# A change to a kernel

A Trainium2 kernel in raw Bass. Each change is traced through the code before it is run; then its result is given, and at the end why.

## The inputs

From the reference program:

~~~python
D_MODEL = 2048
BATCH = 1
SEQ = 256
DEPTH = 1
MLA_HEADS = 8
MLA_NOPE = 128
MLA_ROPE = 64
MLA_V = 128
KV_RANK = 512
ROPE_THETA = 10000.0
MLA_WIDTH = MLA_HEADS * MLA_V
DIFF_HEADS = 8
DIFF_QK = 64
DIFF_V = 2 * DIFF_QK
DIFF_WIDTH = DIFF_HEADS * DIFF_V
Q_BLOCK = 128
EPS = 1e-6
NEG_INF = -1e30
SPLITS = (
    MLA_HEADS * (MLA_NOPE + MLA_ROPE),
    KV_RANK,
    MLA_ROPE,
    DIFF_HEADS * 2 * DIFF_QK,
    DIFF_HEADS * 2 * DIFF_QK,
    DIFF_WIDTH,
    MLA_WIDTH,
    DIFF_WIDTH,
    D_MODEL,
    D_MODEL,
)
IN_WIDTH = sum(SPLITS)
kernel_name = "hybrid_mla_diffattn_gated_block"
_drawn_inputs = setup_inputs
def setup_inputs(seed: int = 0) -> dict:
    key = jax.random.key(seed)
    ks = jax.random.split(key, 20)
    f32 = jnp.float32
    def w(k, shape, fan_in, mult=1.0):
        return jax.random.normal(k, shape, f32) * (mult * fan_in ** -0.5)
    def gain(k, shape):
        return 1.0 + 0.02 * jax.random.normal(k, shape, f32)
    x = jax.random.normal(ks[0], (BATCH, SEQ, D_MODEL), f32)
    c = jax.random.normal(ks[1], (BATCH, D_MODEL), f32)
    positions = jnp.broadcast_to(jnp.arange(SEQ, dtype=jnp.int32)[None, :], (BATCH, SEQ))
    return {
        "x": x,
        "c": c,
        "positions": positions,
        "w_ada": w(ks[2], (DEPTH, D_MODEL, 3 * D_MODEL), D_MODEL, 0.2),
        "b_ada": 0.01 * jax.random.normal(ks[3], (DEPTH, 3 * D_MODEL), f32),
        "g_pre": gain(ks[4], (DEPTH, D_MODEL)),
        "w_in": w(ks[5], (DEPTH, D_MODEL, IN_WIDTH), D_MODEL),
        "g_kv": gain(ks[6], (DEPTH, KV_RANK)),
        "w_ukv": w(ks[7], (DEPTH, KV_RANK, MLA_HEADS * (MLA_NOPE + MLA_V)), KV_RANK),
        "lambda_q1": 0.1 * jax.random.normal(ks[8], (DEPTH, DIFF_QK), f32),
        "lambda_k1": 0.1 * jax.random.normal(ks[9], (DEPTH, DIFF_QK), f32),
        "lambda_q2": 0.1 * jax.random.normal(ks[10], (DEPTH, DIFF_QK), f32),
        "lambda_k2": 0.1 * jax.random.normal(ks[11], (DEPTH, DIFF_QK), f32),
        "g_subln": gain(ks[12], (DEPTH, DIFF_V)),
        "w_o_mla": w(ks[13], (DEPTH, MLA_WIDTH, D_MODEL), MLA_WIDTH),
        "w_o_diff": w(ks[14], (DEPTH, DIFF_WIDTH, D_MODEL), DIFF_WIDTH),
        "w_out": w(ks[15], (DEPTH, D_MODEL, D_MODEL), D_MODEL),
        "g_post": gain(ks[16], (DEPTH, D_MODEL)),
    }
def setup_inputs(seed=0):
    import zlib
    import numpy as np
    out = dict(_drawn_inputs(seed))
    spreads = {}
    factors = {'b_ada': 4.638,
     'g_pre': 8.0,
     'g_kv': 8.0,
     'lambda_q1': 3.606,
     'lambda_k1': 193.784,
     'lambda_q2': 200.0,
     'g_subln': 143.095,
     'g_post': 80.458,
     'lambda_k2': 3.066}
    for name, (base, spread) in spreads.items():
        noise = np.random.default_rng([zlib.crc32(name.encode()), seed]).standard_normal(out[name].shape)
        drawn = base * np.exp(spread * noise) if base else spread * noise
        out[name] = __import__('jax').numpy.asarray(drawn.astype(out[name].dtype))
    for name, factor in factors.items():
        out[name] = (out[name] * factor).astype(out[name].dtype)
    return out
~~~

## The kernel

This version passes the check below. Parts that the changes do not touch are left out, as marked.

~~~python
from contextlib import ExitStack
import math
import concourse.bass as bass
from concourse import mybir
F32 = mybir.dt.float32
F32R = mybir.dt.float32r
BF16 = mybir.dt.bfloat16
I32 = mybir.dt.int32
ALU = mybir.AluOpType
ACT = mybir.ActivationFunctionType
AX_X = mybir.AxisListType.X
P = 128
D = 2048
SEQ = 256
TOK = SEQ // P
KT = D // P
CH = 512
HEADS = 8
NOPE = 128
ROPE = 64
HALF = ROPE // 2
QH = NOPE + ROPE
# ... lines 23 to 28 left out
LAMBDA_INIT = 0.8 - 0.6 * math.exp(-0.3 * 0)
SLOPES = [2.0 ** (-8.0 * (h + 1) / HEADS) for h in range(HEADS)]
ROPE_FREQ = [10000.0 ** (-i / HALF) for i in range(HALF)]
RING = 4
ADA_RING = 8
PIECE = 1024
KEYS = P + SEQ
C_Q, C_CKV, C_KR = 0, 1536, 2048
C_QD, C_KD, C_VD, C_GM, C_GD, C_MM, C_MD = 2112, 3136, 4160, 5184, 6208, 7232, 9280
V_SHIFT, V_SCALE, V_GPRE, V_C, V_GKV, V_GSUB = 0, 16, 32, 48, 64, 68
NVEC = 69
SQ_SCALE, SQ_CLAMP, SQ_LIMIT = 2.0 ** -40, 2.0 ** 25, 2.0 ** (128 - 80)
# ... lines 41 to 65 left out
EARLY_PAIRS = {}
for _, job, pairs in VISITS:
# ... lines 68 to 71 left out
def hybrid_block(nc, x, c, positions, w_ada, b_ada, g_pre, w_in, g_kv, w_ukv,
# ... lines 73 to 94 left out
    for a, (kind, n) in enumerate(make_jobs(), start=3):
        done = EARLY_PAIRS.get((kind, n), 0)
# ... lines 97 to 101 left out
    NP = len(pieces)
    first_piece = lambda kind, n: start[acc_of[kind, n]]
# ... lines 104 to 116 left out
    pe_after = {p: [] for p in range(-1, NP)}
    act_after = {p: [] for p in range(-1, NP)}
    dve_after = {p: [] for p in range(-1, NP)}
    with ExitStack() as ctx:
        KB = 1024
# ... lines 122 to 125 left out
        def sb(name, shape, dt, offset=None):
            size = 4 if dt != BF16 else 2
            for s in shape[1:]:
                size *= s
            if offset is None:
                offset = room((size + 31) // 32 * 32)
            return nc.alloc_sbuf_tensor_at(name, shape, dt, offset=offset)
# ... lines 133 to 138 stand in the diff
        w_hi, w_lo = w_both[:, :, 0, :], w_both[:, :, 1, :]
        kr_slot = lambda p: w_both[:, p % RING, :, :].rearrange("p c n -> p (c n)")
        kr_half = lambda p, c: kr_slot(p).rearrange("p (t c n) -> p t c n", c=2, n=ROPE)[:, :, c, :]
        kr_raw_piece = lambda p: w_raw[:, p % RING, :].rearrange("p (t n) -> p t n", n=ROPE)
        r_h_hi, r_h_lo, r_o_hi, r_o_lo = room(16 * KB), room(16 * KB), room(16 * KB), room(16 * KB)
        r_a, r_b, r_c = room(32 * KB), room(24 * KB), room(16 * KB)
# ... lines 145 to 148 left out
        o_hi = sb("o_hi", [P, KT, SEQ], F32R, r_o_hi)
        o_lo = sb("o_lo", [P, KT, SEQ], F32R, r_o_lo)
# ... lines 151 to 172 left out
        gate_ring = sb("gate_ring", [P, 2, PIECE], F32, r_a + 24 * KB)
        q_tok = sb("q_tok", [P, TOK, HEADS * QH], F32, r_b)
        qr_tok = sb("qr_tok", [P, TOK, HEADS, ROPE], F32, r_b + 12 * KB)
        lam_in = sb("lam_in", [P, 4, DQK], F32, r_b + 20 * KB)
        angle = sb("angle", [P, 5, TOK * HALF], F32, r_b + 22 * KB)
        lam_prod = sb("lam_prod", [P, 2, DQK], F32, r_b + 23 * KB + 256)
        qdT = sb("qdT", [P, HEADS, SEQ], F32, r_b)
        kdT = sb("kdT", [P, HEADS, SEQ], F32, r_b + 8 * KB)
        v_diff = sb("v_diff", [P, TOK, HEADS * P], F32, r_b + 16 * KB)
        ada_rings = [sb("ada_ring", [P, ADA_RING // 2, 2, 2, 2 * P], F32, r_c),
                     sb("ada_ring2", [P, ADA_RING // 2, 2, 2, 2 * P], F32, r_b)]
        silu_gate = sb("silu_gate", [P, 2, TOK, D // 2], F32, r_c)
        bias_gain = sb("bias_gain", [P, 2, CH], F32, r_c + 4 * KB)
        m_hi = sb("m_hi", [P, KT, SEQ], F32R, r_b)
        m_lo = sb("m_lo", [P, KT, SEQ], F32R, r_b + 16 * KB)
        stage = sb("stage", [P, TOK, CH], F32)
        tmp = sb("tmp", [P, CH], F32)
        ada_acc = sb("ada_acc", [P, 2, CH], F32)
        r_p = room(2 * 2 * KEYS * 4 + KEYS * 4 + TOK * P * 4)
        probs = sb("probs", [P, 2, 2, KEYS], F32, r_p)
        probsT = sb("probsT", [P, KEYS], F32, r_p + 4 * KEYS * 4)
        o_gated = sb("o_gated", [P, TOK, P], F32, r_p + 5 * KEYS * 4)
# ... lines 195 to 209 left out
        gain_tmp = sb("gain_tmp", [P, 2], F32)
        mod_sums = sb("mod_sums", [P, 4], F32)
        NR = 3 + HEADS
        R_X, R_CKV, R_HEAD, R_Y = 0, 1, 2, 2 + HEADS
        sumsq = sb("sumsq", [P, NR, TOK], F32)
        variance = sb("variance", [P, NR, TOK], F32)
        rstd = sb("rstd", [P, NR, TOK], F32)
        power = sb("power", [P, TOK], F32)
        in_range = sb("in_range", [P, TOK], F32)
        y_sq = sb("y_sq", [P, TOK, 4], F32)
        maxes = sb("maxes", [P, 2, 4], F32)
        neg_max = sb("neg_max", [P, 2, 4], F32)
        sums = sb("sums", [P, 2, 4], F32)
# ... lines 223 to 229 stand in the diff
            return ctx.enter_context(nc.semaphore(name))
        raw_in = [sem(f"raw_in{i}") for i in range(RING)]
        ada_in = [sem(f"ada_in{i}") for i in range(ADA_RING)]
        gate_in = [sem(f"gate_in{i}") for i in range(2)]
# ... lines 234 to 238 left out
        x_sq, rstd_ready, diag_ready = sem("x_sq"), sem("rstd_ready"), sem("diag_ready")
# ... lines 240 to 242 left out
        ada_used, ada_turned, ada_read, mod_ready = (
            sem("ada_used"), sem("ada_turned"), sem("ada_read"), sem("mod_ready"))
# ... lines 245 to 253 left out
        weights_ready = sem("weights_ready")
        pT_made, pT_copied = sem("pT_made"), sem("pT_copied")
        pv_done, head_sq, o_gated_ready = sem("pv_done"), sem("head_sq"), sem("o_gated_ready")
        oT_made, o_hi_ready, o_lo_ready = sem("oT_made"), sem("o_hi_ready"), sem("o_lo_ready")
        sig_ready, merged_ready = sem("sig_ready"), sem("merged_ready")
        mT_made, m_hi_ready, m_lo_ready = sem("mT_made"), sem("m_hi_ready"), sem("m_lo_ready")
        gate_used, gate_acc_ready, gate_summed, gg_ready, bias_in = (
            sem("gate_used"), sem("gate_acc_ready"), sem("gate_summed"), sem("gg_ready"), sem("bias_in"))
        x_again_in, out_ready, out_done = (
            sem("x_again_in"), sem("out_ready"), sem("out_done"))
        y_made = sem("y_made")
# ... lines 265 to 278 stand in the diff
        by_act = [a for a in range(3 + len(make_jobs())) if a not in by_dve]
        def dve_reads(kind, n):
            return by_dve.index(acc_of[kind, n]) + 1
        def wait_acc_read(eng, a):
# ... lines 283 to 285 left out
                eng.wait_ge(yg_ready, TOK * (pieces[start[a]][2] + 1))
            else:
# ... lines 288 to 295 stand in the diff
            return 4 + g % 4 if g < G_KN else 5
        ada_before = {}
        for j in range(KT // 2 - 1):
            own = first_part[j]
            for q in range(KT // 2):
                place = 1 + q // 2 if j == 0 else q * (len(own) - 1) // (KT // 2)
                ada_before.setdefault(own[place], []).append((j + 1, q))
        sum_before = {first_part[j][-1]: j + 1 for j in range(KT // 2 - 1)}
        sums_until = lambda p: 1 + sum(place <= p for place in sum_before)
        h_after = {0: 0} | {place + 2: j for place, j in sum_before.items()}
        first_use = {}
        for p in range(PH1):
# ... lines 308 to 314 stand in the diff
        @block.sync
        def _(sp):
            for t in range(TOK):
                sp.dma_start(x_tok[:, t, :], x[0, t * P:(t + 1) * P, :]).then_inc(x_in[t], 16)
            def load_ada(j, q):
                n = j * (KT // 2) + q
                if n >= ADA_RING:
                    sp.wait_ge(ada_used, n - ADA_RING + 1)
                for s in range(2):
                    col = s * D + j * 2 * P
                    sp.dma_start(ada_slot(n)[:, :, s, :],
                                 w_ada[0, 2 * q * P:2 * (q + 1) * P, col:col + 2 * P]
                                 .rearrange("(t p) n -> p t n", p=P)).then_inc(ada_in[n % ADA_RING], 16)
            def load_gate(n, i):
# ... lines 329 to 335 stand in the diff
                sp.dma_start(gate_ring[:, k % 2, :].rearrange("p (t n) -> p t n", t=2),
                             w_ada[0, 2 * i * P:2 * (i + 1) * P, col:col + CH]
                             .rearrange("(t p) n -> p t n", p=P)).then_inc(gate_in[k % 2], 16)
            def load_bias_gain(n):
                if n == 0:
                    sp.wait_ge(o_gated_ready, HEADS)
                else:
                    sp.wait_ge(gg_ready, n)
                sp.dma_start(bias_gain[:, 0, :], b_ada[0, 2 * D + n * CH:2 * D + (n + 1) * CH]
                             .partition_broadcast(P)).then_inc(bias_in, 16)
                sp.dma_start(bias_gain[:, 1, :], g_post[0, n * CH:(n + 1) * CH]
                             .partition_broadcast(P)).then_inc(bias_in, 16)
            def load_piece(p, kind, n, i):
                if p >= RING:
                    sp.wait_ge(lo_done, p - RING + 1)
                dst = w_raw[:, p % RING, :]
                dst = dst.rearrange("p (t n) -> p t n", n=ROPE if kind == "kr" else CH)
                sp.dma_start(dst, piece_source(kind, n, i)).then_inc(raw_in[p % RING], 16)
# ... lines 354 to 357 left out
            for p, (a, kind, n, i, first, last) in enumerate(pieces):
# ... lines 359 to 362 left out
                if p == 40:
                    with nc.allow_non_contiguous_dma(reason="256 positions, once"):
                        sp.dma_start(pos_q[:, :], positions[0, :].rearrange("(t p) -> p t", p=P)).then_inc(pos_in, 16)
                if p == 41:
                    sp.dma_start(pos_row[:, :], positions[0, :].partition_broadcast(P)).then_inc(pos_row_in, 16)
                if 42 <= p < 46:
                    v = (lambda_q1, lambda_k1, lambda_q2, lambda_k2)[p - 42]
                    sp.dma_start(lam_in[:, p - 42, :], v[0, :].partition_broadcast(P)).then_inc(lam_ld, 16)
# ... lines 371 to 374 left out
                if kind == "wout" and n == 0 and i == 0:
                    sp.wait_ge(piece_used, last_piece("md", 3) + 1)
                    for t in range(TOK):
                        sp.dma_start(x_again[:, t, :], x[0, t * P:(t + 1) * P, :]).then_inc(x_again_in, 16)
            for k, (t, part) in enumerate(OUT_PARTS):
                sp.wait_ge(out_ready, k + 1)
                sp.dma_start(out[0, t * P:(t + 1) * P, part], yg[:, t, part]).then_inc(out_done, 16)
            sp.wait_ge(out_done, 16 * len(OUT_PARTS))
        @block.gpsimd
        def _(pool):
# ... lines 385 to 396 left out
            def inverse_root(k, need, count, width):
                pool.wait_ge(need, count)
                nc.gpsimd.tensor_scalar(variance[:, k, :], sumsq[:, k, :], 1.0 / width, EPS,
                                        ALU.mult, ALU.add).then_inc(var_ready, 1)
                pool.wait_ge(var_ready, k)
                nc.gpsimd.tensor_tensor(rstd[:, k, :], variance[:, k, :], power[:, :], ALU.pow).then_inc(rstd_ready, 1)
            pool.wait_ge(pool_step, 2)
            for t in range(TOK):
                pool.wait_ge(x_sq, t + 1)
                nc.gpsimd.tensor_scalar(variance[:, R_X, t:t + 1], sumsq[:, R_X, t:t + 1], 1.0 / D, EPS,
                                        ALU.mult, ALU.add).then_inc(x_var, 1)
# ... lines 408 to 416 left out
                                    fill=NEG_INF / MLA_SCALE, base=0, pattern=[[-1, P]],
                                    channel_multiplier=1).then_inc(consts, 1)
# ... lines 419 to 434 stand in the diff
                pool.wait_ge(head_sq, h + 1)
                nc.gpsimd.tensor_scalar(in_range[:, :], sumsq[:, k, :], SQ_LIMIT, SQ_SCALE, ALU.is_lt, ALU.mult)
                nc.gpsimd.tensor_scalar(variance[:, k, :], sumsq[:, k, :], 1.0 / P, EPS * SQ_SCALE ** 2,
                                        ALU.mult, ALU.add).then_inc(var_ready, 1)
# ... lines 439 to 459 stand in the diff
                                        ALU.mult, ALU.add).then_inc(var_ready, 1)
                pool.wait_ge(var_ready, R_Y + t)
                nc.gpsimd.tensor_tensor(rstd[:, R_Y, t:t + 1], variance[:, R_Y, t:t + 1], power[:, 0:1],
# ... lines 463 to 465 left out
            def run(eng):
                eng.wait_ge(tr_made, g + 1)
                act.copy(dst, ps[:, group_bank(g), 0:dst_size(dst)]).then_inc(tr_copied, 1)
# ... lines 469 to 480 left out
            def run(eng):
                eng.wait_ge(piece_used, end[a] + 1)
                body(eng, banks(a)).then_inc(acc_read_act, 1)
# ... lines 484 to 500 left out
            def run(eng):
                if n == 0:
                    eng.wait_ge(early_read, len(VISITS))
                    eng.wait_ge(ada_used, (KT // 2) ** 2)
                else:
                    eng.wait_ge(acc_read_dve, dve_reads("gate", n))
                act.activation(silu_gate[:, n // 2, :, n % 2 * CH:(n % 2 + 1) * CH], gate_part_sum[:, n, :, :],
                               ACT.Silu).then_inc(silu_ready, 1)
# ... lines 509 to 513 left out
            def run(eng):
                eng.wait_ge(piece_used, visit_end[v] + 1)
                act.copy(part_sum(VISITS[v][1]), ps[:, 6:8, :]).then_inc(early_read, 1)
# ... lines 517 to 547 left out
        def act_ckv_hi(eng):
# ... lines 549 to 556 left out
            act.copy(ckv_signal[:, 0:1], cols[:, 0:1]).then_inc(tr_copied, 2)
        ckv_signal = sb("ckv_signal", [P, 1], F32)
        def act_exps(m):
            def run(eng):
                if m == 0:
                    eng.wait_ge(lam_dots, 1)
                    act.activation(lam_exp[:, :], lam_dot[:, :], ACT.Exp).then_inc(lam_exps, 1)
# ... lines 564 to 580 left out
        def act_copy_probs(m):
            def run(eng):
                eng.wait_ge(pT_made, m + 1)
                if m >= 1:
                    eng.wait_ge(pv_done, m)
                act.copy(probsT[:, :], ps[:, 6, 0:KEYS]).then_inc(pT_copied, 1)
            return run
        def act_o_hi(m):
            def run(eng):
                eng.wait_ge(oT_made, m + 1)
                scale = 1.0 if m < HEADS else cols[:, NVEC:NVEC + 1]
                act.activation(o_hi[:, m, :], ps[:, 7, SEQ:2 * SEQ], ACT.Copy, scale=scale).then_inc(o_hi_ready, 1)
            return run
        def act_m_hi(n):
            def run(eng):
                eng.wait_ge(mT_made, n + 1)
                act.copy(m_hi[:, 4 * n:4 * n + 4, :], ps[:, 4:6, :]).then_inc(m_hi_ready, 1)
# ... lines 598 to 682 left out
        def _(eng):
# ... lines 684 to 739 left out
        def link(eng, ins):
            steps[0] += 1
            ins.then_inc(dve_step, 1)
            eng.wait_ge(dve_step, steps[0])
        def dve_rope(t, src, dst, heads):
            def run(eng):
                c_ = cos[:, t:t + 1, :].to_broadcast([P, heads, HALF])
                s_ = sin[:, t:t + 1, :].to_broadcast([P, heads, HALF])
                a, b = rot_a[:, 0:heads, :], rot_b[:, 0:heads, :]
                x1, x2 = src[:, :, 0:HALF], src[:, :, HALF:ROPE]
                dve.tensor_tensor(a, x1, c_, ALU.mult)
                link(eng, dve.tensor_tensor(b, x2, s_, ALU.mult))
                link(eng, dve.tensor_tensor(dst[:, :, 0:HALF], a, b, ALU.subtract))
                dve.tensor_tensor(a, x2, c_, ALU.mult)
                link(eng, dve.tensor_tensor(b, x1, s_, ALU.mult))
                link(eng, dve.tensor_tensor(dst[:, :, HALF:ROPE], a, b, ALU.add))
            return run
        def q_rope(t):
            def run(eng):
                if t == 0:
                    eng.wait_ge(acc_read_act, 3)
                    eng.wait_ge(cossin_ready, 1)
                src = q_tok[:, t, :].rearrange("p (h d) -> p h d", d=QH)[:, :, NOPE:QH]
                dve_rope(t, src, qr_tok[:, t, :, :], HEADS)(eng)
            return run
        def join_kr(eng):
            eng.wait_ge(kr_turned, 1)
            parts = ps[:, 7, 0:TOK * P].rearrange("p (t c n) -> p t c n", t=TOK, c=2)
            dve.tensor_copy(kr_tok[:, :, :], parts[:, :, 1, :]).then_inc(kr_split, 1)
            eng.wait_ge(kr_split, 1)
            dve.tensor_tensor(kr_tok[:, :, :], kr_tok[:, :, :], parts[:, :, 0, :], ALU.add).then_inc(kr_ready, 1)
# ... lines 771 to 782 left out
        def scale_ckv(eng):
            eng.wait_ge(rstd_ready, R_CKV)
# ... lines 785 to 787 left out
        def dve_ckv_lo(eng):
# ... lines 789 to 798 left out
            dve.memset(gain_tmp[:, 0:1], 0.0).then_inc(ckv_lo, 2)
        def mla_max(h):
            def run(eng):
                eng.wait_ge(scores_ready, h + 1)
                diagonal = ps[:, 4, 0:2 * SEQ].rearrange("p (b n) -> p b n", b=2)[:, :, 0:P]
                link(eng, dve.tensor_tensor(diagonal, diagonal, causal[:, :].unsqueeze(1).to_broadcast([P, 2, P]), ALU.add))
                dve.reduce_max(maxes[:, h % 2, 0:1], ps[:, 4, 0:P], AX_X)
                link(eng, dve.reduce_max(maxes[:, h % 2, 1:2], ps[:, 4, P:KEYS], AX_X))
                if h >= 2:
                    eng.wait_ge(exps_done, h - 1)
                dve.tensor_scalar(neg_max[:, h % 2, 0:2], maxes[:, h % 2, 0:2], -MLA_SCALE, None,
                                  ALU.mult).then_inc(max_ready, 1)
            return run
        def add_early(v):
            def run(eng):
                job = VISITS[v][1]
                before = max(w for w in range(v) if VISITS[w][1] == job)
                eng.wait_ge(piece_used, visit_end[v] + 1)
                eng.wait_ge(early_read, before + 1)
                if job[0] == "ckv":
                    eng.wait_ge(h_lo_ready, KT // 2)
                dst = stage[:, :, :] if job[0] == "ckv" else part_sum(job)
                dve.tensor_tensor(dst, part_sum(job), ps[:, 6:8, :], ALU.add).then_inc(early_read, 1)
            return run
        def add_late(job):
            def run(eng):
                a = acc_of[job]
                eng.wait_ge(piece_used, end[a] + 1)
                eng.wait_ge(early_read, len(VISITS))
                part = part_sum(job)
                dst = part if job[0] == "gate" else v_diff[:, :, job[1] * CH:(job[1] + 1) * CH]
                dve.tensor_tensor(dst, part, ps[:, banks(a):banks(a) + TOK, :], ALU.add).then_inc(acc_read_dve, 1)
            return run
        def mla_out(h):
            def run(eng):
                eng.wait_ge(pv_done, h + 1)
                link(eng, dve.reciprocal(recip[:, h % 2, 0:2], sums[:, h % 2, 0:2]))
                if h == 0:
                    eng.wait_ge(silu_ready, 4)
                if h >= 1:
                    eng.wait_ge(oT_made, h)
                for t in range(TOK):
                    ins = dve.scalar_tensor_tensor(
                        out=o_gated[:, t, :], in0=ps[:, 7, t * P:(t + 1) * P], scalar=recip[:, h % 2, t:t + 1],
                        in1=silu_gate[:, 0, t, h * P:(h + 1) * P], op0=ALU.mult, op1=ALU.mult)
                ins.then_inc(o_gated_ready, 1)
            return run
        def dve_o_lo(m):
# ... lines 847 to 857 stand in the diff
            def run(eng):
                if m % 2 == h % 2 and m >= 2:
                    eng.wait_ge(pT_made, m - 1)
                eng.wait_ge(scores_ready, m + 1)
                dst = probs[:, m % 2, :, :]
# ... lines 863 to 866 left out
                link(eng, dve.tensor_reduce(maxes[:, m % 2, 2:4], dst[:, :, P:KEYS], AX_X, ALU.max))
# ... lines 868 to 870 left out
        def diff_weights(h):
            m = HEADS + h
# ... lines 873 to 896 stand in the diff
                                                   in1=part, op0=ALU.max, op1=ALU.mult,
                                                   accum_out=sumsq[:, R_HEAD + h, t:t + 1])
                ins.then_inc(head_sq, 1)
            return run
        def diff_out(h):
            def run(eng):
                eng.wait_ge(rstd_ready, R_HEAD + h)
                eng.wait_ge(oT_made, HEADS + h)
                for t in range(TOK):
                    ins = dve.scalar_tensor_tensor(
                        out=o_gated[:, t, :], in0=ps[:, 7, t * P:(t + 1) * P], scalar=rstd[:, R_HEAD + h, t:t + 1],
                        in1=silu_gate[:, 1, t, h * P:(h + 1) * P], op0=ALU.mult, op1=ALU.mult)
                ins.then_inc(o_gated_ready, 1)
            return run
        def merge_mla(n):
            def run(eng):
                a = acc_of["wom", n]
                eng.wait_ge(piece_used, end[a] + 1)
                eng.wait_ge(acc_read_act, by_act.index(acc_of["mm", n]) + 1)
                for t in range(TOK):
                    ins = dve.tensor_tensor(merged[:, t, n * CH:(n + 1) * CH], ps[:, banks(a) + t, :],
                                            stage[:, t, :], ALU.mult)
                ins.then_inc(acc_read_dve, 1)
            return run
        def merge_diff(n):
            def run(eng):
                a = acc_of["wod", n]
                eng.wait_ge(piece_used, end[a] + 1)
                eng.wait_ge(acc_read_act, by_act.index(acc_of["md", n]) + 1)
                for t in range(TOK):
                    link(eng, dve.tensor_tensor(stage[:, t, :], ps[:, banks(a) + t, :], stage[:, t, :], ALU.mult))
                    part = merged[:, t, n * CH:(n + 1) * CH]
                    link(eng, dve.tensor_tensor(part, part, stage[:, t, :], ALU.add))
                dve.memset(gain_tmp[:, 0:1], 0.0).then_inc(acc_read_dve, 1)
            return run
        def dve_m_lo(n):
            def run(eng):
                eng.wait_ge(m_hi_ready, n + 1)
                dve.tensor_tensor(m_lo[:, 4 * n:4 * n + 4, :].rearrange("p (b k) s -> p b (k s)", b=2), ps[:, 4:6, :],
                                  m_hi[:, 4 * n:4 * n + 4, :].rearrange("p (b k) s -> p b (k s)", b=2).bitcast(F32),
                                  ALU.subtract).then_inc(m_lo_ready, 1)
            return run
        def add_rows(eng, acc, src, cc, fresh, last, signal):
            if fresh:
                ins = dve.tensor_scalar(acc, src, cc, None, ALU.mult)
            else:
                eng.wait_ge(*last)
                ins = dve.scalar_tensor_tensor(out=acc, in0=src, scalar=cc, in1=acc, op0=ALU.mult, op1=ALU.add)
            ins.then_inc(signal, 1)
        def gate_part(k):
            def run(eng):
                n, i = k // (KT // 2), k % (KT // 2)
                eng.wait_ge(gate_in[k % 2], 16 * (k // 2 + 1))
                if i == 0 and n >= 1:
# ... lines 951 to 963 stand in the diff
            def run(eng):
                eng.wait_ge(gate_summed, n + 1)
                eng.wait_ge(bias_in, 32 * (n + 1))
                link(eng, dve.tensor_tensor(tmp[:, :], ps[:, 6, :], bias_gain[:, 0, :], ALU.add))
                dve.tensor_tensor(post_gain[:, n * CH:(n + 1) * CH], tmp[:, :], bias_gain[:, 1, :],
                                  ALU.mult).then_inc(gg_ready, 1)
                eng.wait_ge(gg_ready, n + 1)
            return run
        def y_gain(n, tiles):
            def run(eng):
# ... lines 974 to 977 left out
                for t in tiles:
# ... lines 979 to 982 left out
                    if n == 3:
                        dve.tensor_reduce(sumsq[:, R_Y, t:t + 1], y_sq[:, t, :], AX_X, ALU.add).then_inc(y_sums, 1)
# ... lines 985 to 997 left out
        dve_after[PH1 + 6].append(q_rope(1))
        dve_after[PH1 + 7].append(kr_rope)
        dve_after[group_at[G_CKV][1]].append(dve_ckv_lo)
        for h in range(HEADS):
            s, t, v, g = mla_at[h]
            dve_after[s + 4].append(mla_max(h))
# ... lines 1004 to 1014 stand in the diff
            dve_after[merge_at[n] + 4].append(dve_m_lo(n))
            dve_after[gate_end[n] + 1].append(join_gate(n))
            dve_after[gate_sum_at[n] + 4].append(gate_finish(n))
        for n in range(3):
            dve_after[min(last_piece("wout", n) + 3, NP - 1)].append(y_gain(n, range(TOK)))
        for p, parts in gate_parts_at.items():
# ... lines 1021 to 1023 left out
        def _(eng):
            def ada_part(j, q):
                n = j * (KT // 2) + q
                if q == 0 and j >= 2:
                    eng.wait_ge(ada_turned, j - 1)
                eng.wait_ge(ada_in[n % ADA_RING], 32 * (n // ADA_RING + 1))
                acc = acc_of_group(j)
                for t, done in ((1, ada_odd), (0, ada_used)):
                    row = ada_slot(n)[:, t, :, :].rearrange("p s n -> p (s n)")
                    cc = cols[:, V_C + 2 * q + t:V_C + 2 * q + t + 1]
                    add_rows(eng, acc[:, t, :], row, cc, q == 0, (done, n), done)
            def make_h_lo(j):
# ... lines 1036 to 1043 left out
                dve.tensor_tensor(h_lo[:, 2 * j:2 * j + 2, :].rearrange("p k s -> p (k s)"), stage[:, 0, :],
                                  h_hi[:, 2 * j:2 * j + 2, :].rearrange("p k s -> p (k s)").bitcast(F32),
                                  ALU.subtract).then_inc(h_lo_ready, 1)
            def angles():
# ... lines 1048 to 1073 left out
                dve.memset(gain_tmp[:, 0:1], 0.0).then_inc(angles_ready, 1)
            def mix_products():
# ... lines 1076 to 1078 left out
                dve.tensor_reduce(lam_dot[:, :], lam_prod[:, :, :], AX_X, ALU.add).then_inc(lam_dots, 1)
            def distances():
# ... lines 1081 to 1083 left out
                for lo, t, n in ((0, 0, P), (P, 1, SEQ)):
                    d_, n_ = dist[:, lo:lo + n], tmp[:, SEQ:SEQ + n]
                    link(eng, dve.tensor_scalar(d_, tmp[:, 0:n], pos_qf[:, t:t + 1], None, ALU.subtract))
                    link(eng, dve.tensor_scalar(n_, d_, -1.0, None, ALU.mult))
                    link(eng, dve.tensor_tensor(d_, d_, n_, ALU.max))
                for lo in (0, SEQ):
# ... lines 1090 to 1097 stand in the diff
            eng.wait_ge(cols_T, 1)
            dve.tensor_copy(cols[:, 0:NVEC], ps[:, 7, 0:NVEC]).then_inc(cols_ready, 1)
            eng.wait_ge(cols_ready, 1)
            dve.tensor_scalar(cols[:, NVEC:NVEC + 1], cols[:, V_GSUB:V_GSUB + 1], 1.0 - LAMBDA_INIT, None, ALU.mult)
            dve.scalar_tensor_tensor(out=cols[:, V_SCALE:V_SCALE + KT], in0=cols[:, V_SCALE:V_SCALE + KT], scalar=1.0,
                                     in1=cols[:, V_GPRE:V_GPRE + KT], op0=ALU.add,
# ... lines 1104 to 1115 left out
            for p, (a, kind, n, i, first, last) in enumerate(pieces):
# ... lines 1117 to 1119 left out
                if kind == "kr":
                    dve.tensor_tensor(kr_half(p, 1), kr_raw_piece(p), kr_half(p, 0).bitcast(F32),
                                      ALU.subtract).then_inc(lo_done, 1)
                else:
                    dve.tensor_tensor(w_lo[:, p % RING, :], w_raw[:, p % RING, :],
                                      w_hi[:, p % RING, :].bitcast(F32), ALU.subtract).then_inc(lo_done, 1)
# ... lines 1126 to 1138 left out
            for t in range(TOK):
# ... lines 1140 to 1142 left out
                for tile, part in OUT_PARTS:
                    if tile == t:
                        dve.scalar_tensor_tensor(out=yg[:, t, part], in0=yg[:, t, part], scalar=rstd[:, R_Y, t:t + 1],
                                                 in1=x_again[:, t, part], op0=ALU.mult,
                                                 op1=ALU.add).then_inc(out_ready, 1)
        @block.tensor
        def _(pe):
            mm = nc.tensor.matmul
            tr = nc.tensor.transpose
            def turn_ada(j):
# ... lines 1153 to 1162 left out
                ins.then_inc(ada_turned, 1)
            def group(g):
# ... lines 1165 to 1183 left out
                for b in range(2):
                    if g == G_KR and b:
                        break
                    for t in range(TOK):
                        if g < G_CKV:
                            src = q_tok[:, t, (2 * g + b) * QH:(2 * g + b) * QH + NOPE]
                        elif G_QR <= g < G_KR:
                            k = 2 * (2 * (g - G_QR) + b)
                            src = qr_tok[:, t, k:k + 2, :].rearrange("p h d -> p (h d)")
                        elif g < G_QR:
                            k = 2 * (g - G_CKV) + b
                            src = stage[:, t, k * P:(k + 1) * P]
                        elif g == G_KR:
                            src = kr_dup[:, t, :]
                        elif g < G_D:
                            col = (g - G_KN) % 2 * 256 + b * P
                            src = stage[:, t, col:col + P]
                        else:
                            k = 2 * ((g - G_D) % 2) + b
                            src = stage[:, t, k * P:(k + 1) * P]
                        ins = tr(ps[:, bank, b * SEQ + t * P:b * SEQ + (t + 1) * P], src, ident[:, :])
                ins.then_inc(tr_made, 1)
            def mla_scores(h):
# ... lines 1207 to 1218 left out
            def diff_scores_pe(h):
                if h == 0:
                    pe.wait_ge(tr_copied, N_GROUPS)
                else:
                    pe.wait_ge(scores_read, h)
                for w in range(2):
                    for t, (lo, keys) in enumerate(((0, P), (P, SEQ))):
                        ins = mm(ps[:, 4 + w, lo:lo + keys], lhsT=qdT[w * DQK:(w + 1) * DQK, h, t * P:(t + 1) * P],
                                 rhs=kdT[w * DQK:(w + 1) * DQK, h, 0:keys], start=True, stop=True)
                ins.then_inc(scores_ready, 1)
            def transpose_probs(m):
                if m < HEADS:
                    pe.wait_ge(exps_done, m + 1)
                else:
                    pe.wait_ge(weights_ready, m - HEADS + 1)
                if m >= 1:
                    pe.wait_ge(pT_copied, m)
                sums = sum(place < (mla_at + diff_at)[m][1] for place in gate_sum_at)
                if sums:
                    pe.wait_ge(gg_ready, sums)
# ... lines 1239 to 1241 left out
            def values(m):
                pe.wait_ge(pT_copied, m + 1)
                if m >= 1:
                    pe.wait_ge(o_gated_ready, m)
                    pe.wait_ge(o_lo_ready, m)
# ... lines 1247 to 1252 left out
                mm(ps[:, 7, P:2 * P], lhsT=probsT[:, 2 * P:3 * P], rhs=v(1), start=False, stop=True).then_inc(pv_done, 1)
            def transpose_out(m):
                pe.wait_ge(o_gated_ready, m + 1)
                if m >= 1:
                    pe.wait_ge(o_lo_ready, m)
                for t in range(TOK):
                    ins = tr(ps[:, 7, SEQ + t * P:SEQ + (t + 1) * P], o_gated[:, t, :], ident[:, :])
                ins.then_inc(oT_made, 1)
# ... lines 1261 to 1269 left out
            def gate_sum(n):
# ... lines 1271 to 1273 left out
                pe.wait_ge(pT_copied, HEADS + sum(gate_sum_at[n] > at[1] for at in diff_at))
                mm(ps[:, 6, :], lhsT=ones[:, :], rhs=ada_acc[:, 0, :], start=True, stop=True).then_inc(gate_summed, 1)
# ... lines 1276 to 1279 left out
                    ins = tr(ps[:, 7, t * P:(t + 1) * P], kr_raw[:, t * P:(t + 1) * P], ident[:, :])
                ins.then_inc(kr_turned, 1)
# ... lines 1282 to 1293 stand in the diff
            pe.wait_ge(consts, 2)
            pe.wait_ge(vec_in, 16 * 5)
            tr(ps[:, 7, 0:NVEC], vec_rows[0:NVEC, :], ident[0:NVEC, 0:NVEC]).then_inc(cols_T, 1)
# ... lines 1297 to 1310 left out
            for p, (a, kind, n, i, first, last) in enumerate(pieces[:NP - LAST_GROUP]):
# ... lines 1312 to 1325 left out
                if kind == "wom" and n == 0 and first:
                    pe.wait_ge(o_lo_ready, HEADS)
                if kind == "wod" and n == 0 and first:
                    pe.wait_ge(o_lo_ready, 2 * HEADS)
# ... lines 1330 to 1348 left out
                for r, t in order:
                    k = 2 * i + r + (HEADS if kind == "wod" else 0)
                    hi = w_hi[:, p % RING, r * wide:(r + 1) * wide]
                    lo = w_lo[:, p % RING, r * wide:(r + 1) * wide]
# ... lines 1353 to 1366 left out
            for t in range(TOK):
                q = slice(t * P, (t + 1) * P)
                for p in tail:
                    pe.wait_ge(lo_done, p + 1)
                    for r in range(2):
                        k = 2 * pieces[p][3] + r
                        hi, lo = (w[:, p % RING, r * CH:(r + 1) * CH] for w in (w_hi, w_lo))
# ... lines 1374 to 1399 left out
~~~

## The check

Each version is built for the chip and then run in the instruction-level simulator with its race detector on. The run must end, and the outputs must be finite and agree with the reference within bounds. A version can fail by a data race, a semaphore race, a deadlock, NaN or inf, wrong values, a read of memory that it has not written, or a refusal by the build. The simulator fills memory that was never written with NaN and refuses most reads of bytes that still belong to an earlier tile. The race detector takes semaphore waits and drains, with what follows from them, as order. Queue order serves between TensorE's matmuls and transposes, except in the row-tile case below; on another engine it does not order a compute instruction's write after an earlier compute instruction's read, whatever the distance. It also counts as data races, when nothing orders them, two engines on one PSUM bank and 32-partition quadrant, reads included; two matmuls from different row tiles of one tiling mode into one bank and quadrant; and two Pool instructions in which different Q7 cores both read or both write the same 16 partitions, the cores being counted from each operand's start partition. A wait on an engine's compute instruction covers its earlier compute instructions. Most reads of SBUF or PSUM bytes last written under another tensor's name are refused, padding included.

## Change 1, to the kernel above

~~~diff
--- before.py
+++ after.py
@@ -133,6 +133,8 @@
         cols = sb("cols", [P, NVEC + 3], F32)
         causal = sb("causal", [P, P], F32)
         half_rows = sb("half_rows", [P, 2], F32)
+        ratio = sb("ratio", [P, 2, TOK], F32)
+        first_scale = sb("first_scale", [P, 2, 2, TOK], F32)
         room(17 * KB - at[0])
         w_raw = sb("w_raw", [P, RING, PIECE], F32)
         w_both = sb("w_both", [P, RING, 2, PIECE], F32R)
@@ -223,7 +225,7 @@
         recip = sb("recip", [P, 2, 4], F32)
         lam_dot = sb("lam_dot", [P, 2], F32)
         lam_exp = sb("lam_exp", [P, 2], F32)
-        lam = sb("lam", [P, 1], F32)
+        neg_lam = sb("neg_lam", [P, 1], F32)
         assert at[0] <= 229368, at[0]
         ps = ctx.enter_context(nc.psum_tensor("ps", [P, 8, CH], F32))
         def sem(name):
@@ -265,14 +267,13 @@
         y_squared = [sem(f"y_squared{t}") for t in range(TOK)]
         yg_ready = sem("yg_ready")
         y_root = sem("y_root")
-        y_sums, root_ready = sem("y_sums"), sem("root_ready")
+        y_sums, root_ready, head_root_ready = sem("y_sums"), sem("root_ready"), sem("head_root_ready")
         silu_ready = sem("silu_ready")
         early_read = sem("early_read")
         kr_turned, kr_split, kr_ready = sem("kr_turned"), sem("kr_split"), sem("kr_ready")
-        gate_used_pool = sem("gate_used_pool")
+        gate_odd = sem("gate_odd")
         gate_joined = sem("gate_joined")
         ada_odd = sem("ada_odd")
-        odd_products = sem("odd_products")
         dve_step, pool_step = sem("dve_step"), sem("pool_step")
         block = ctx.enter_context(nc.Block())
         by_dve = [a for a in range(3, 3 + len(make_jobs())) if pieces[start[a]][1] in ("vd", "gate", "wom", "wod")]
@@ -288,8 +289,8 @@
                 eng.wait_ge(acc_read_act, by_act.index(a) + 1)
         MLA0 = last_piece("ukv", 0) + 6
         DIFF0 = first_piece("mm", 0) + 4
-        mla_at = [(MLA0 + 4 * h, MLA0 + 4 * h + 3, MLA0 + 4 * h + 5, MLA0 + 4 * h + 7) for h in range(HEADS)]
-        diff_at = [(DIFF0 + 5 * h, DIFF0 + 5 * h + 6, DIFF0 + 5 * h + 8, DIFF0 + 5 * h + 11) for h in range(HEADS)]
+        mla_at = [(MLA0 + 4 * h, MLA0 + 4 * h + 4, MLA0 + 4 * h + 6, MLA0 + 4 * h + 8) for h in range(HEADS)]
+        diff_at = [(DIFF0 + 5 * h, DIFF0 + 5 * h + 5, DIFF0 + 5 * h + 7, DIFF0 + 5 * h + 10) for h in range(HEADS)]
         G_QN, G_CKV, G_QR, G_KR, G_KN, G_D = 0, 4, 6, 8, 9, 13
         N_GROUPS = G_D + 8
         def group_bank(g):
@@ -308,7 +309,7 @@
             first_use.setdefault(pieces[p][3], p)
         acc_of_group = lambda j: ada_acc if j % 2 == 0 else ada_acc2
         ada_slot = lambda n: ada_rings[n % ADA_RING // 4][:, n % 4, :, :, :]
-        GATE0, GATE_STEP = first_piece("mm", 0) + 5, 3
+        GATE0, GATE_STEP = first_piece("mm", 0) + 52, 2
         gate_parts_at = {GATE0 + GATE_STEP * k: (k,) for k in range(4 * (KT // 2))}
         gate_end = [GATE0 + GATE_STEP * (8 * n + 7) for n in range(4)]
         gate_sum_at = [gate_end[n] + (n > 0) for n in range(4)]
@@ -329,7 +330,6 @@
                 k = n * (KT // 2) + i
                 if k >= 2:
                     sp.wait_ge(gate_used, k - 1)
-                    sp.wait_ge(gate_used_pool, k - 1)
                 else:
                     sp.wait_ge(pv_done, HEADS)
                 col = 2 * D + n * CH
@@ -419,16 +419,6 @@
             nc.gpsimd.affine_select(out=causal_far[:, :], in_=causal_far[:, :], compare_op=ALU.is_ge,
                                     fill=-NEG_INF / min(SLOPES), base=0, pattern=[[-1, P]],
                                     channel_multiplier=1).then_inc(consts, 1)
-            products = [0]
-            def add_odd_rows(ring, cc, fresh, used, count):
-                if fresh:
-                    nc.gpsimd.tensor_scalar(ada_acc[:, 1, :], ring, cc, None, ALU.mult).then_inc(used, 1)
-                else:
-                    products[0] += 1
-                    nc.gpsimd.tensor_scalar(ring, ring, cc, None, ALU.mult).then_inc(odd_products, 1)
-                    pool.wait_ge(odd_products, products[0])
-                    pool.wait_ge(used, count - 1)
-                    nc.gpsimd.tensor_tensor(ada_acc[:, 1, :], ada_acc[:, 1, :], ring, ALU.add).then_inc(used, 1)
             inverse_root(R_CKV, ckv_sq, 1, RANK)
             def head_root(h):
                 k = R_HEAD + h
@@ -439,21 +429,12 @@
                 pool.wait_ge(var_ready, k)
                 nc.gpsimd.tensor_tensor(variance[:, k, :], variance[:, k, :], power[:, :], ALU.pow).then_inc(root_ready, 1)
                 pool.wait_ge(root_ready, h + 1)
-                nc.gpsimd.tensor_tensor(rstd[:, k, :], variance[:, k, :], in_range[:, :], ALU.mult).then_inc(rstd_ready, 1)
+                nc.gpsimd.tensor_tensor(rstd[:, k, :], variance[:, k, :], in_range[:, :], ALU.mult).then_inc(head_root_ready, 1)
+                pool.wait_ge(head_root_ready, h + 1)
+                nc.gpsimd.tensor_tensor(rstd[:, k, :], rstd[:, k, :], first_scale[:, h % 2, 1, :], ALU.mult).then_inc(rstd_ready, 1)
                 pool.wait_ge(rstd_ready, k)
-            def odd_gate_rows(k):
-                n, i = k // (KT // 2), k % (KT // 2)
-                pool.wait_ge(gate_in[k % 2], 16 * (k // 2 + 1))
-                if k == 0:
-                    pool.wait_ge(ada_turned, KT // 2)
-                if i == 0 and n >= 1:
-                    pool.wait_ge(gate_summed, n)
-                add_odd_rows(gate_ring[:, k % 2, CH:2 * CH], cols[:, V_C + 2 * i + 1:V_C + 2 * i + 2],
-                             i == 0, gate_used_pool, k + 1)
-            work = [(place, 0, lambda k=parts[0]: odd_gate_rows(k)) for place, parts in gate_parts_at.items()]
-            work += [(diff_at[h][2] + 4, 1, lambda h=h: head_root(h)) for h in range(HEADS)]
-            for place, _, run in sorted(work, key=lambda w: w[:2]):
-                run()
+            for h in range(HEADS):
+                head_root(h)
             for t in range(TOK):
                 pool.wait_ge(y_sums, t + 1)
                 nc.gpsimd.tensor_scalar(variance[:, R_Y, t:t + 1], sumsq[:, R_Y, t:t + 1], 1.0 / D, EPS,
@@ -847,11 +828,12 @@
             def run(eng):
                 src = ps[:, 7, SEQ:2 * SEQ]
                 eng.wait_ge(o_hi_ready, m + 1)
-                if m >= HEADS:
-                    link(eng, dve.tensor_scalar(tmp[:, 0:SEQ], src, cols[:, NVEC:NVEC + 1], None, ALU.mult))
-                    src = tmp[:, 0:SEQ]
-                link(eng, dve.tensor_tensor(o_lo[:, m, :], src, o_hi[:, m, :].bitcast(F32), ALU.subtract))
-                dve.memset(gain_tmp[:, 0:1], 0.0).then_inc(o_lo_ready, 1)
+                if m < HEADS:
+                    ins = dve.tensor_tensor(o_lo[:, m, :], src, o_hi[:, m, :].bitcast(F32), ALU.subtract)
+                else:
+                    ins = dve.scalar_tensor_tensor(out=o_lo[:, m, :], in0=src, scalar=cols[:, NVEC:NVEC + 1],
+                                                   in1=o_hi[:, m, :].bitcast(F32), op0=ALU.mult, op1=ALU.subtract)
+                ins.then_inc(o_lo_ready, 1)
             return run
         def diff_scores(h):
             m = HEADS + h
@@ -873,24 +855,24 @@
             def run(eng):
                 eng.wait_ge(exps_done, m + 1)
                 link(eng, dve.reciprocal(recip[:, m % 2, :], sums[:, m % 2, :]))
-                second = recip[:, m % 2, :].rearrange("p (b w) -> p b w", w=2)[:, :, 1]
-                link(eng, dve.tensor_scalar(second, second, lam[:, 0:1], None, ALU.mult))
-                spans = ((0, P), (P, KEYS))
-                for b, (lo, hi) in enumerate(spans):
-                    ins = dve.tensor_scalar(probs[:, m % 2, 1, lo:hi], probs[:, m % 2, 1, lo:hi],
-                                            recip[:, m % 2, 2 * b + 1:2 * b + 2], None, ALU.mult)
+                by_map = lambda x, w: x[:, m % 2, :].rearrange("p (b w) -> p b w", w=2)[:, :, w]
+                dve.tensor_scalar(first_scale[:, m % 2, 0, :], by_map(recip, 0), SQ_SCALE, None, ALU.mult)
+                dve.tensor_copy(first_scale[:, m % 2, 1, :], by_map(recip, 0))
+                link(eng, dve.scalar_tensor_tensor(out=ratio[:, m % 2, :], in0=by_map(recip, 1), scalar=neg_lam[:, 0:1],
+                                                   in1=by_map(sums, 0), op0=ALU.mult, op1=ALU.mult))
+                for b, (lo, hi) in enumerate(((0, P), (P, KEYS))):
+                    ins = dve.scalar_tensor_tensor(
+                        out=probs[:, m % 2, 0, lo:hi], in0=probs[:, m % 2, 1, lo:hi], scalar=ratio[:, m % 2, b:b + 1],
+                        in1=probs[:, m % 2, 0, lo:hi], op0=ALU.mult, op1=ALU.add)
+                ins.then_inc(weights_ready, 1)
+            return run
+        def head_squares(h):
+            def run(eng):
+                eng.wait_ge(pv_done, HEADS + h + 1)
+                for t in range(TOK):
+                    ins = dve.tensor_scalar(tmp[:, t * P:(t + 1) * P], ps[:, 7, t * P:(t + 1) * P],
+                                            first_scale[:, h % 2, 0, t:t + 1], SQ_CLAMP, ALU.mult, ALU.min)
                 link(eng, ins)
-                for b, (lo, hi) in enumerate(spans):
-                    ins = dve.scalar_tensor_tensor(
-                        out=probs[:, m % 2, 0, lo:hi], in0=probs[:, m % 2, 0, lo:hi],
-                        scalar=recip[:, m % 2, 2 * b:2 * b + 1], in1=probs[:, m % 2, 1, lo:hi],
-                        op0=ALU.mult, op1=ALU.subtract)
-                ins.then_inc(weights_ready, 1)
-            return run
-        def head_squares(h):
-            def run(eng):
-                eng.wait_ge(pv_done, HEADS + h + 1)
-                link(eng, dve.tensor_scalar(tmp[:, 0:SEQ], ps[:, 7, 0:SEQ], SQ_SCALE, SQ_CLAMP, ALU.mult, ALU.min))
                 for t in range(TOK):
                     part = tmp[:, t * P:(t + 1) * P]
                     ins = dve.scalar_tensor_tensor(out=tmp[:, SEQ + t * P:SEQ + (t + 1) * P], in0=part, scalar=-SQ_CLAMP,
@@ -951,13 +933,13 @@
                     eng.wait_ge(gate_summed, n)
                 if k == 0:
                     eng.wait_ge(ada_turned, KT // 2)
-                add_rows(eng, ada_acc[:, 0, :], gate_ring[:, k % 2, 0:CH], cols[:, V_C + 2 * i:V_C + 2 * i + 1], i == 0,
-                         (gate_used, k), gate_used)
+                for t, done in ((1, gate_odd), (0, gate_used)):
+                    add_rows(eng, ada_acc[:, t, :], gate_ring[:, k % 2, t * CH:(t + 1) * CH],
+                             cols[:, V_C + 2 * i + t:V_C + 2 * i + t + 1], i == 0, (done, k), done)
             return run
         def join_gate(n):
             def run(eng):
                 eng.wait_ge(gate_used, (n + 1) * (KT // 2))
-                eng.wait_ge(gate_used_pool, (n + 1) * (KT // 2))
                 dve.tensor_tensor(ada_acc[:, 0, :], ada_acc[:, 0, :], ada_acc[:, 1, :], ALU.add).then_inc(gate_joined, 1)
             return run
         def gate_finish(n):
@@ -1004,11 +986,14 @@
             dve_after[v + 4].append(mla_out(h))
             dve_after[g + 4].append(dve_o_lo(h))
             s, t, v, g = diff_at[h]
+            dve_after[g + 4].append(dve_o_lo(HEADS + h))
+            dve_after[v + 4].append(head_squares(h))
+        for h in range(HEADS):
+            s, t, v, g = diff_at[h]
             dve_after[s + 4].append(diff_scores(h))
-            dve_after[s + 8].append(diff_weights(h))
-            dve_after[v + 4].append(head_squares(h))
-            dve_after[v + 5].append(diff_out(h))
-            dve_after[g + 4].append(dve_o_lo(HEADS + h))
+            dve_after[s + 7].append(diff_weights(h))
+        for h in range(HEADS):
+            dve_after[diff_at[h][2] + 5].append(diff_out(h))
         for n in range(4):
             dve_after[last_piece("wom", n) + 3].append(merge_mla(n))
             dve_after[last_piece("wod", n) + 3].append(merge_diff(n))
@@ -1090,8 +1075,8 @@
                     link(eng, dve.tensor_tensor(dist[:, lo:lo + P], dist[:, lo:lo + P], causal_far[:, :], ALU.add))
             def mix_weight():
                 eng.wait_ge(lam_exps, 1)
-                link(eng, dve.scalar_tensor_tensor(out=lam[:, :], in0=lam_exp[:, 0:1], scalar=LAMBDA_INIT,
-                                                   in1=lam_exp[:, 1:2], op0=ALU.add, op1=ALU.subtract))
+                link(eng, dve.scalar_tensor_tensor(out=neg_lam[:, :], in0=lam_exp[:, 1:2], scalar=LAMBDA_INIT,
+                                                   in1=lam_exp[:, 0:1], op0=ALU.subtract, op1=ALU.subtract))
             def make_diag(t):
                 eng.wait_ge(x_root, t + 1)
                 dve.tensor_scalar(x_diag[:, t, :], ident[:, :], rstd[:, R_X, t:t + 1], None, ALU.mult).then_inc(diag_ready, 1)
@@ -1282,12 +1267,14 @@
             pe_after[PH1 + 3].append(turn_kr)
             for g in range(N_GROUPS):
                 pe_after[group_at[g][0]].append(lambda g=g: group(g))
+            for m, place in enumerate(mla_at + diff_at):
+                pe_after[place[3]].append(lambda m=m: transpose_out(m))
+                pe_after[place[2]].append(lambda m=m: values(m))
+            for m, place in enumerate(mla_at + diff_at):
+                pe_after[place[1]].append(lambda m=m: transpose_probs(m))
             for h in range(HEADS):
-                for m, place, scores in ((h, mla_at[h], mla_scores), (HEADS + h, diff_at[h], diff_scores_pe)):
-                    pe_after[place[0]].append(lambda h=h, f=scores: f(h))
-                    pe_after[place[1]].append(lambda m=m: transpose_probs(m))
-                    pe_after[place[2]].append(lambda m=m: values(m))
-                    pe_after[place[3]].append(lambda m=m: transpose_out(m))
+                pe_after[mla_at[h][0]].append(lambda h=h: mla_scores(h))
+                pe_after[diff_at[h][0]].append(lambda h=h: diff_scores_pe(h))
             for n in range(4):
                 pe_after[merge_at[n]].append(lambda n=n: transpose_merged(n))
                 pe_after[gate_sum_at[n]].append(lambda n=n: gate_sum(n))
~~~

### Trace

Step 1. Hunks in order.
- SBUF: new `ratio` (16 B) and `first_scale` (32 B) before `room(17 * KB - at[0])`; `lam` becomes `neg_lam`.
- Semaphores: `head_root_ready` and `gate_odd` added; `gate_used_pool` and `odd_products` gone.
- Places: mla offsets become 0/4/6/8 (step 4), diff 0/5/7/10 (step 5); gate parts start at mm0+52, step 2.
- SP: one wait dropped in `load_gate`.
- Pool: odd gate rows removed; `head_root` multiplies by `first_scale[:, h % 2, 1, :]`.
- DVE: `dve_o_lo` shortened; `diff_weights` and `head_squares` rewritten; `gate_part` takes both halves; `join_gate` loses a wait; append order changed; `mix_weight` negated.
- PE: append order is outs, values, probs, scores.

Step 2. Algebra. `neg_lam = (e2 - 0.2) - e1`, which is -(e1 - e2 + 0.2). `ratio = r2 * neg_lam * s1`, so slot 0 becomes p1 - lam*s1*r2*p2, that is s1 times the true weights. PV in bank 7 is s1 times the true output. `head_squares` multiplies by r1*2^-40, giving the old squares. `rstd` times r1 then makes `diff_out` give the old product. `by_map` picks index 2b+w, the layout the removed lines used. The `EPS * SQ_SCALE ** 2` term still matches.

Step 3. Can s1*lam overflow? s1 is at most about 256, so lam would have to exceed roughly 1e36 while remaining finite in the reference. The scaled lambda inputs give large exponents, with dots of standard deviation near 50, so the window of about 83 to 88 exists but is narrow. Below it, `ps` stays finite, the clamp acts, and 0 times finite is 0. The drawn value is not printed, so this remains a small risk.

Step 4. `first_scale`. Written by two DVE instructions, followed by `link(...)` on the ratio instruction. That wait covers both. Pool reads after `head_sq` h+1, which DVE raises later. Slot reuse: `diff_weights(h+2)` sits at 5(h+2)+7 = 5h+17. Who proves the Pool read of head h is over? `diff_out(h)` at 5h+12 waits `rstd_ready` 2+h, raised by the very instruction that reads `first_scale`. Count: ckv gives 1, head 0 gives 2, head 7 gives 9. DVE's own read in `head_squares(h)` at 5h+11 ends in a `link`. Both orders hold.

Step 5. Pool in place. `rstd` is written, then `pool.wait_ge(head_root_ready, h + 1)`, then rewritten. The Trainium skill warns that consecutive Pool instructions do not bar the cores; the wait separates them. The next head's `in_range` write follows that wait as well.

Step 6. `ratio`, `sums`, `recip`. `ratio` is linked before its readers, and reuse two heads later follows several links. ACT may refill `sums[m%2]` only for m+2, whose scores are reduced by `diff_scores(h+2)` at 5h+14, after the weights at 5h+7. For MLA, `mla_max(h+2)` at 4h+12 follows `mla_out(h)` at 4h+10. The precise ACT wait is left out, though `max_ready` feeds it.

Step 7. `dve_o_lo`. Without the link, `o_lo_ready` now rides on the producing instruction, and PE waits on it before touching bank 7. It has one PSUM input, a [P,1] SBUF scalar and one SBUF input: legal for VectorE. `tmp` is no longer used there.

Step 8. MLA order. PE: @4 probs0, scores1; @6 values0; @8 out0, probs1, scores2; @10 values1. DVE can be at most four places ahead of PE with a ring of 4. values1@10 needs `o_lo(0)`, DVE @12: within 14. out0@8 needs `mla_out(0)` @10: within 12. At DVE place 12 `o_lo(0)` is appended before `mla_max(2)`, and out0 precedes scores2 on PE. Last head: out7@36, needing `mla_out(7)` @38. No cycle.

Step 9. Diff order. DVE: sc0@4, w0@7, sc1@9, sq0@11, w1@12, out0@12, o_lo0@14, sc2@14, sq1@16, w2@17, out1@17. PE: scores0@0; @5 probs0, scores1; @7 values0; @10 out0, probs1, scores2; @12 values1. probs0@5 needs w0@7. out0@10 needs DVE out0@12, preceded by w1, which needs only scores1@5. values1@12 needs o_lo0@14. `diff_scores(2)` needs `pT_made` 9, from probs0. A middle trip, j=4: @20 out2, probs3, scores4; out2 needs DVE out2@22. Last: out7@45, DVE out7@47, o_lo@49. All within four. Bank 7: squares and out read before `transpose_out`, gated by `o_gated_ready`; ACT's o_hi and DVE's o_lo finish before `values` by `o_lo_ready`. ACT placements are left out.

Step 10. Gate halves. For k=0 both writes are fresh after `ada_turned` 8. For k=1 each half waits its own semaphore at 1. k=8 waits `gate_summed` 1 before overwriting. `gate_used` rises on the t=0 half, issued second, so `join_gate`'s wait at 8 covers the odd half, and SP's `gate_used` k-1 covers both reads of ring slot k%2. The dropped Pool waits had no other reader.

Step 11. Bank 6. Diff probs occupy places mm0+9 to mm0+44; gate sums begin at mm0+52+14=66. Thus `gate_sum` waits `pT_copied` 16, which is reached, and `sums` in `transpose_probs` is 0. `join_gate(0)` at gate_end+1 is within four of PE's gate_end, and precedes part 8 at gate_end+2. Last part is mm0+114, finish at mm0+119. With 24 pieces per n plus 32 of wout, inferred from K sizes, the list extends to about mm0+128, so it fits. `gate_ring` now lives longer; the offsets of `merged`, `post_gain` and `yg` are left out.

Step 12. SP look-ahead. `load_gate(k)` needs part k-2, now 4 places before part k instead of 6. Loading too early would stall SP before the piece DVE needs. The load's place is left out, so no cycle can be shown.

Step 13. Space. Padded, the new tensors add 64 B in front of a padding `room`. Whether 17 KB still has that slack cannot be formed from the printed lines.

Step 14. Weighing. No printed line yields a failure. The riskiest new access is Pool's read of `first_scale` against its rewrite two heads later, closed by `eng.wait_ge(rstd_ready, R_HEAD + h)` in `diff_out`. Residual doubts are SP gate placement, slack before 17 KB, and an extreme lambda. The forecast is a pass.

Verdict before the run: it passes the check (chance of passing: 84 in 100).

### Result

The version read memory that it had not written, or went out of bounds.

~~~text
RuntimeError: Attempt to read data for sbuf tensor m_lo_98 (id: 55) accessed memory that's potentially conflicting with
  - bias_gain_96 (line 132, 
~~~

## Trying a fix

The message, cut after "line 132", refuses a read of `m_lo` whose bytes conflict with `bias_gain`. `m_lo` fills `r_b` + 16 to 32 KB. If `r_c` directly follows the 24 KB `r_b`, `bias_gain` at `r_c` + 4 KB lies over `m_lo[:, 12:16]`, which `dve_m_lo(3)` writes. Every bias load and `gate_finish` must therefore precede `dve_m_lo(3)`. The old last part was mm0+5+93=98, finish 103. GATE0 52 with step 2 gives 114, finish 119, and `load_bias_gain(3)` waits for `gate_finish(2)` at 103; `dve_m_lo(3)` likely stands at 104 or 105. The repair must restore finish 103: GATE0 = 98-62 = 36. The first `gate_sum` is then at 50, still past the last probs at 44. Moving `bias_gain` would need space that is free at that time.

~~~diff
--- before.py
+++ after.py
@@ -310,5 +310,5 @@
         acc_of_group = lambda j: ada_acc if j % 2 == 0 else ada_acc2
         ada_slot = lambda n: ada_rings[n % ADA_RING // 4][:, n % 4, :, :, :]
-        GATE0, GATE_STEP = first_piece("mm", 0) + 52, 2
+        GATE0, GATE_STEP = first_piece("mm", 0) + 36, 2
         gate_parts_at = {GATE0 + GATE_STEP * k: (k,) for k in range(4 * (KT // 2))}
         gate_end = [GATE0 + GATE_STEP * (8 * n + 7) for n in range(4)]
~~~

The last gate part, sum and finish return to mm0+98, 99 and 103, the places of the passing version, so `m_lo` should again be the last writer. Part 8 at 52 waits for the sum at 50, which needs `join_gate(0)` at 51, appended after `diff_out(7)`; no cycle appears. The new risks are gate parts among diff heads 5 to 7, left-out load places, and a race that the first error hid. A pass is likely. Chance of passing: 83 in 100.

The patched version passed the check.

The run confirms that restoring the end of the gate work to its old places cures the fault. The patched version was not run on a chip. It gives up part of the later start: parts 0 to 7 now stand at mm0+36 to 50, beside the last diff heads. The place 104 or 105 for `dve_m_lo(3)` is a guess, since `merge_at` is left out, as are the places of the bias loads. "Must restore finish 103" is too strong: while `bias_gain` stays at `r_c` + 4 KB, the bias work has to precede `dve_m_lo(3)`, and 103 is only a place known to have passed. Part 0 also meets head 4, whose `diff_out` is at 36.

## Why change 1 failed

The rule is the check's: most reads of bytes last written under another tensor's name are refused. Before the change, `dve_m_lo(3)` had no wait of its own for the bias loads. Its place after `gate_finish(3)` on VectorE, inferred because `merge_at` is left out, protected it: `gate_finish(3)` waits for the last load through `bias_in` and ends with a wait on `gg_ready`. By the code's offsets a chip would also multiply the overwritten bytes, giving wrong sums; not run.

The trace in hindsight. Step 11 computed the decisive number, finish at mm0+119, and counted the piece list to about mm0+128 with 32 `wout` pieces. It used this only to show that the work fits before the end. It then asked about `gate_ring`, and no step visited `bias_gain`, although `gate_finish` reads `bias_gain[:, 0, :]` and `load_bias_gain` writes it by DMA.

The `n > 0` branch of `load_bias_gain` has only `sp.wait_ge(gg_ready, n)` and no wait that concerns `m_lo`. Step 14's "No printed line yields a failure" was therefore too sure: the overlap and the later load can both be read from printed lines, although the exact place of `dve_m_lo(3)` cannot. By the trace's own count of 24 pieces per n, `wout` starts near mm0+96, before gate sum 3 at mm0+115.

The other doubts weighed in step 14 (SP placement, the 17 KB slack, an extreme lambda) are not what the message reports. The patched version leaves the slack and the lambda arithmetic unchanged, and moves only the places of the gate work.

To carry over. When a change moves work later in a kernel with hand-placed overlapping buffers, list every buffer that work reads or loads, compute its byte range, and compare its new last use with the first write of each later tensor sharing those bytes.
